# A change to a kernel

A Trainium2 kernel in Tile. Each change is traced through the code before it is run; then its result is given, and at the end why.

## The inputs

From the reference program:

~~~python
D_MODEL = 1024
BATCH = 1
SEQ = 512
DEPTH = 1
CTX_LEN = 256
GRID_W = 64
CHUNK = 64
N_DIR = 2
GLA_HEADS = 4
GLA_DK = 64
GLA_DV = 128
GLA_RANK = 16
GLA_TAU = 16.0
GLA_QK = GLA_HEADS * GLA_DK
GLA_V = GLA_HEADS * GLA_DV
GDN_HEADS = 4
GDN_DK = 128
GDN_DV = 128
GDN_QK = GDN_HEADS * GDN_DK
GDN_V = GDN_HEADS * GDN_DV
CONV_K = 3
CONV_CH = 2 * GDN_QK + GDN_V
EPS = 1e-6
SPLIT_SIZES = (GLA_QK, GLA_QK, GLA_V, GLA_V, N_DIR * GLA_RANK,
               GDN_QK, GDN_QK, GDN_V, GDN_V, N_DIR * GDN_HEADS, N_DIR * GDN_HEADS,
               2 * D_MODEL)
D_IN = sum(SPLIT_SIZES)
DEPTH_2 = 2
HEAD_DIM = 64
NSA_HEADS = 4
NSA_KV_HEADS = 1
CMP_LEN = 32
CMP_STRIDE = 16
CMP_HIDDEN = 128
SEL_BLOCK = 64
SEL_TOP = 16
NSA_WINDOW = 512
MLA_HEADS = 4
MLA_Q_RANK = 256
MLA_KV_RANK = 128
MLA_NOPE = 64
MLA_ROPE = 32
MLA_V = 64
ROPE_THETA = 10000.0
SWA_HEADS = 8
SWA_KV_HEADS = 1
SWA_WINDOW = 128
REL_BUCKETS = 32
REL_MAX_DIST = 512
N_BIAS_HEADS = NSA_HEADS + SWA_HEADS
NEG = -1e30
def setup_inputs(seed=0):
    out = dict(first_inputs(seed))
    for name, value in second_inputs(seed + 1).items():
        if name != "x":
            out[name + "_2"] = value
    return out
def setup_inputs(seed=0):
    import zlib
    import numpy as np
    out = dict(_drawn_inputs(seed))
    spreads = {}
    factors = {'c_ctx': 2.693,
     'gla_ub': 5.999,
     'gla_onorm': 4.464,
     'gdn_onorm': 4.427,
     'b_gate': 4.251,
     'mla_q_norm_2': 3.016,
     'swa_sinks_2': 6.147}
    for name, (base, spread) in spreads.items():
        noise = np.random.default_rng([zlib.crc32(name.encode()), seed]).standard_normal(out[name].shape)
        drawn = base * np.exp(spread * noise) if base else spread * noise
        out[name] = __import__('jax').numpy.asarray(drawn.astype(out[name].dtype))
    for name, factor in factors.items():
        out[name] = (out[name] * factor).astype(out[name].dtype)
    return out
~~~

## The kernel

This version passes the check below. Parts that the changes do not touch are left out, as marked.

~~~python
import math
from contextlib import ExitStack
from itertools import zip_longest
import numpy as np
import concourse.bass as bass
import concourse.tile as tile
from concourse import mybir
F32 = mybir.dt.float32
F32R = mybir.dt.float32r
I32 = mybir.dt.int32
AF = mybir.ActivationFunctionType
ALU = mybir.AluOpType
AX = mybir.AxisListType
PSUM = bass.MemoryType.PSUM
DRAM = bass.MemoryType.DRAM
P = 128
D = 1024
KT = D // P
T = 512
TC = 256
TA = T + TC
NT = T // P
NTC = TC // P
EPS = 1e-6
NEG = -1e30
X0 = TC
def const_tables():
    c = {}
    s, t = np.arange(P)[:, None], np.arange(64)[None, :]
    m = s % 64
    c["mx_f"] = np.where(t < m, 0.0, -NEG)
    c["mx_b"] = np.where(t > m, 0.0, -NEG)
    c["mn_f"] = np.where(m <= t, 0.0, NEG)
    c["mn_b"] = np.where(m >= t, 0.0, NEG)
    t = np.arange(P)[None, :]
    c["lev"] = (s // 64 == t // 64) & (s // 32 != t // 32)
    c["blk4"] = s // 32 == np.arange(4)[None]
    c["blk2"] = m // 32 == np.arange(2)[None]
    return {k: np.ascontiguousarray(v, np.float32) for k, v in c.items()}
def const_tables_gla():
    c = {}
    s, t = np.arange(P)[:, None], np.arange(P)[None, :]
    c["diag2"] = 2.0 * np.eye(P)
    for m in (64, 32, 16, 8, 4, 2, 1):
        c[f"gl{m}"] = (s // (2 * m) == t // (2 * m)) & (s // m != t // m)
    return {k: np.ascontiguousarray(v, np.float32) for k, v in c.items()}
def const_tables_tri():
    c = {}
    s, t = np.arange(P)[:, None], np.arange(P)[None, :]
    same = s // 64 == t // 64
    c["tri_f"] = same & (s <= t)
    c["tri_b"] = same & (s >= t)
    c["tri_a"] = same
    return {k: np.ascontiguousarray(v, np.float32) for k, v in c.items()}
def t5_bucket(d):
    d = np.maximum(d, 0)
    large = 16 + (np.log(np.maximum(d, 1).astype(np.float32) / np.float32(16))
                  / np.float32(math.log(512 / 16)) * np.float32(16)).astype(np.int32)
    return np.where(d < 16, d, np.minimum(large, 31))
def const_tables_2():
    c = {}
    for name, top, window in (("hot", 511, T), ("hots", 255, P)):
        y = np.arange(top + P + 1)
        dist = top - y
        ok = (dist >= 0) & (dist < window)
        a = np.zeros((P, y.size))
        a[t5_bucket(dist), y] = ok
        a[32] = np.where(ok, 0.0, NEG)
        c[name] = a
    hot = {k: np.ascontiguousarray(v, np.float32) for k, v in c.items()}
    c = {}
    i = np.arange(P)
    c["causal"] = np.concatenate([np.zeros((P, T - P)), np.where(i[None] <= i[:, None], 0.0, NEG)], axis=1)
    c["late"] = np.repeat((i >= 31)[:, None].astype(float), 4, 1)
    inv = np.float32(10000.0) ** (-np.arange(16, dtype=np.float32) / np.float32(16))
    ang = inv[:, None] * np.arange(T, dtype=np.float32)[None]
    rope = np.zeros((P, T))
    rope[64:80] = rope[80:96] = np.cos(ang)
    rope[96:112] = -np.sin(ang)
    rope[112:128] = np.sin(ang)
    c["rope"] = rope
    return {k: np.ascontiguousarray(v, np.float32) for k, v in c.items()}, hot
def packed(tables):
    at, n = {}, 0
    for name, v in tables.items():
        at[name] = (n, v.shape[1])
        n += v.shape[1]
    return at, n
TABLES = (const_tables(), *const_tables_2(), const_tables_gla(), const_tables_tri())
BANKS = {"mm": "A", "sm": "EBB", "cm0": "AC", "cm1": "A", "tr": "D", "f": "B", "b": "C", "o": "D", "g": "E",
         "st": "BBCCDE", "s": "B", "ot": "C", "oo": "DE", "nv": "A", "nk": "A", "nc": "B", "nq": "A", "ng": "A", "lq": "A", "lk": "A", "gb": "AABBCCDE", "sq": "A", "mp": "AABC", "gp": "A", "lx": "AE", "ly": "B", "gt": "B", "fa": "A", "fb": "A", "fc": "A", "mt": "D", "ga": "A", "ro": "AABBCCDE"}
class K:
    def __init__(self, tc, ins, ctx, dbg=None):
        self.tc, self.nc, self.ins, self.ctx = tc, tc.nc, ins, ctx
        self.dbg = dbg or (lambda *a: None)
        self.n = 0
        self.flip = 0
        self.tables = {}
        self.turn = {}
    def pool(self, name, bufs=1, space=None, stack=None, side=None):
        kw = {} if space is None else {"space": space}
        if side:
            kw["side"] = side
        return (stack or self.ctx).enter_context(self.tc.tile_pool(name=name, bufs=bufs, **kw))
    def t(self, pool, shape, dt=F32, tag=None, bufs=None):
        self.n += 1
        kw = {} if bufs is None else {"bufs": bufs}
        return pool.tile(list(shape), dt, tag=tag or f"t{self.n}", name=f"{tag or 't'}_{self.n}", **kw)
    def one(self, stack, shape, dt=F32, side=None):
        self.n += 1
        return self.t(self.pool(f"p{self.n}", stack=stack, side=side), shape, dt)
    def ps(self, name="sm"):
        self.turn[name] = self.turn.get(name, -1) + 1
        tags = BANKS[name]
        tag = tags[self.turn[name] % len(tags)]
        return self.t(self.psum, [P, 512], F32, tag=tag, bufs=1 + (tag in "ABC"))
    def load_tables(self, which, stack=None, side=None, rows=P, t=None):
        at, n = packed(TABLES[which])
        if t is None:
            t = self.t(self.pool(f"tables{which}", stack=stack, side=side), [P, n], F32)
        self.nc.sync.dma_start(t[:rows], self.ins[f"const{which}"][:rows])
        self.tables.update({name: t[:, a:a + m] for name, (a, m) in at.items()})
    def const(self, name):
        return self.tables[name]
def mm(k, out, lhsT, rhs, start=True, stop=True, **kw):
    return k.nc.tensor.matmul(out, lhsT, rhs, start=start, stop=stop, **kw)
def tr(k, out, in_):
    return k.nc.tensor.transpose(out, in_, k.ident[:in_.shape[0], :in_.shape[0]])
def flat(ap):
    names = " ".join(f"d{i}" for i in range(len(ap.shape)))
    return ap.rearrange(f"{names} -> ({names})") if len(ap.shape) > 1 else ap
def bc(ap, shape):
    return ap.to_broadcast(shape)
def split(k, raw, hi, lo):
    k.nc.scalar.copy(hi, raw)
    k.flip += 1
    eng = k.nc.gpsimd if k.flip % 2 else k.nc.vector
    eng.tensor_tensor(lo, raw, hi.bitcast(F32), op=ALU.subtract)
class Weights:
    def __init__(self, k, src, pieces, kt=KT, width=P):
        w = src.rearrange("(kt p) n -> p kt n", p=P)
        self.per = max(1, 512 // width)
        self.tiles = []
        gaps, at0 = [], 0
        for at, n in sorted((at, n) for _, n, at in pieces) + [(width, 0)]:
            if at > at0:
                gaps.append((at0, at))
            at0 = at + n
        for k0 in range(0, kt, self.per):
            n = min(self.per, kt - k0)
            raw, hi, lo = (k.t(k.wpool, [P, n, width], dt, tag=tag, bufs=k.w_bufs)
                           for tag, dt in (("wraw", F32), ("whi", F32R), ("wlo", F32R)))
            for g0, g1 in gaps:
                k.nc.gpsimd.memset(raw[:, :, g0:g1], 0.0)
            for col, m, at in pieces:
                k.nc.sync.dma_start(raw[:, :, at:at + m], w[:, k0:k0 + n, col:col + m])
            split(k, raw, hi, lo)
            self.tiles.append((hi, lo))
    def __call__(self, kt, c0, n):
        return [x[:, kt % self.per, c0:c0 + n] for x in self.tiles[kt // self.per]]
def three(k, out, a, b, first, last):
    (ahi, alo), (bhi, blo) = a, b
    mm(k, out, ahi, bhi, start=first, stop=False)
    mm(k, out, ahi, blo, start=False, stop=False)
    mm(k, out, alo, bhi, start=False, stop=last)
def project(k, w, h, n=T, c0=0, tag="mm", step=T):
    ps = k.ps(tag)
    m = h[0].shape[1]
    for a in range(0, n, step):
        b = min(a + step, n)
        for kt in range(m):
            three(k, ps[:, a:b], w(kt, c0, P), [x[:, kt, a:b] for x in h], kt == 0, kt == m - 1)
    return ps[:, :n]
def by_tokens(k, w, h, tt, n, ps=None, kts=range(KT)):
    ps = k.ps("mm") if ps is None else ps
    for kt in kts:
        three(k, ps[:, :n], [x[:, kt, tt * P:tt * P + P] for x in h], w(kt, 0, n), kt == 0, kt == KT - 1)
    return ps[:, :n]
def power(k, out, x, scale, eps):
    nc = k.nc
    nc.vector.tensor_scalar(out, x, scale, eps, op0=ALU.mult, op1=ALU.add)
    nc.gpsimd.tensor_tensor(out, out, k.mhalf[:out.shape[0], :out.shape[1]], op=ALU.pow)
def rms_rows(k, pool, x, n, tag):
    nc = k.nc
    junk = k.t(pool, [P, n], F32, tag="junk", bufs=2)
    ss = k.t(pool, [P, 1], F32, tag=tag + "ss", bufs=4)
    nc.scalar.activation(junk, x, AF.Square, accum_out=ss)
    r = k.t(pool, [P, 1], F32, tag=tag + "r", bufs=4)
    power(k, r, ss, 1.0 / n, EPS)
    return r
def setup(k):
    nc = k.nc
    k.cpool = k.pool("consts")
    k.dram = k.pool("dram", space=DRAM)
    k.psum = k.pool("psum", space=PSUM)
    k.wpool = k.pool("w")
    k.w_bufs = 4
    k.ident = k.t(k.cpool, [P, P], F32)
    k.mhalf = k.t(k.cpool, [P, 32], F32)
    nc.vector.memset(k.mhalf, -0.5)
    k.ones = k.t(k.cpool, [P, P], F32)
    nc.vector.memset(k.ones, 1.0)
def load_vectors(k, stack):
    nc, ins, pool = k.nc, k.ins, k.cpool
    first = [("c", "c", 8), ("c_ctx", "c_ctx", 8)]
# ... lines 206 to 209 left out
    k.vec = {}
# ... lines 211 to 213 left out
        st = k.t(tmp, [P, P])
# ... lines 215 to 220 left out
        ps = k.ps("st")
# ... lines 222 to 232 left out
def modulate(k, hx, hc, lhs, tab, tri, room):
    nc, ins = k.nc, k.ins
    V, A, G = nc.vector, nc.scalar, nc.gpsimd
# ... lines 236 to 256 left out
        for kt in range(KT):
# ... lines 258 to 270 left out
                ps = k.ps("st")
# ... lines 272 to 276 left out
        ps = k.ps("st")
# ... lines 278 to 287 left out
        for v, src, (hi, lo) in ((1, cT, hc), (0, xT, hx)):
# ... lines 289 to 293 left out
def silu2(k, out, x, tmp=None):
    tmp = out if tmp is None else tmp
    k.nc.scalar.activation(tmp, x, AF.Tanh, scale=0.5)
    k.nc.vector.scalar_tensor_tensor(out, tmp, 1.0, x, op0=ALU.add, op1=ALU.mult)
def first_block(k, es):
    spill = {n: k.t(k.dram, [m, P, T], F32) for n, m in (("ma", 8), ("bg", 4), ("mb", 8))}
    spill["gt"] = k.t(k.dram, [2, 512], F32)
    win = k.ins["w_in"][0]
    with ExitStack() as e0:
        rq = k.t(k.cpool, [P, NT, 4], F32)
        op = k.pool("o", stack=e0, side="right")
        with ExitStack() as e1:
            hx = [k.one(e1, [P, KT, T], F32R) for _ in range(2)]
            big = k.pool("fb", stack=e1)
            tab = k.t(big, [P, packed(TABLES[0])[1]])
            s = {"kn": k.t(big, [P, 6, 4, P], F32), "v": k.t(big, [P, 6, 4, P], F32),
                 "kc": k.t(big, [P, 4, TC], F32), "kq": k.t(big, [P, 4, 8, P], F32), "rq": rq}
            oa = k.t(op, [P, NT, 4, P], F32, tag="o", bufs=1)
            with ExitStack() as e2:
                hc = [k.one(e2, [P, KT, TC], F32R) for _ in range(2)]
                tri = k.one(e2, [P, 3 * P])
                lhs = k.t(big, [P, KT, 2], F32)
                modulate(k, hx, hc, lhs, tab, tri, [s[n] for n in ("kn", "v", "kq")])
                with ExitStack() as e3:
                    bias_rows(k, e3)
                k.dbg("hx_hi", hx[0].bitcast(F32))
                k.dbg("hx_lo", hx[1].bitcast(F32))
                cp = k.pool("conv", stack=e2)
                with ExitStack() as e3:
                    k.load_tables(3, e3, side="right")
                    lp = k.pool("gla", stack=e3, side="right")
                    gates = small_block(k, big, lp, win, hx, hc)
                    gla(k, lp, win, hx, hc, gates, oa, 0)
                    convs(k, cp, win, hx, hc, 0, s)
                    gla(k, lp, win, hx, hc, gates, oa, 1)
                    k.dbg("oa", oa)
                convs(k, cp, win, hx, hc, 1, s)
            gp = k.pool("gdnp", stack=e1, side="right")
            gc = k.pool("gdnc", stack=e1, side="right")
            fp = k.pool("fill", stack=e1)
            ya = [k.one(e1, [P, 4, T], F32R) for _ in range(2)]
            gla_out(k, fp, win, hx, oa, ya)
            ob = k.t(op, [P, NT, 4, P], F32, tag="o", bufs=1)
            units = [gdn_prepare(k, gp, gc, gates, pp, s) for pp in range(2)]
            for pp in [0, 1, 0, 1, 0, 1]:
                ready = next(units[pp])
                if ready:
                    units[pp] = ready
            gdn_chains(k, gp, gc, gates, s, units, ob)
            fillers(k, fp, win, hx, lhs, ya, spill)
            k.dbg("rq", rq)
            k.dbg("ob", ob)
        x = k.t(k.pool("x", stack=es), [P, NT, D], F32)
        k.lpool = k.pool("layer", stack=es)
        k.nc.sync.dma_start(x, k.ins["x"][0].rearrange("(t p) d -> p t d", p=P))
        merge(k, ob, rq, spill, x)
    return x
def residual_gate(k, pool, lhs, spill):
    nc = k.nc
    ps = k.ps("mm")
    for kt in range(KT):
        for j in range(2):
            w = k.t(k.wpool, [P, 512], F32, tag="wraw", bufs=k.w_bufs)
            nc.sync.dma_start(w, k.ins["w_mod"][0, kt * P:(kt + 1) * P, 2 * D + 512 * j:2 * D + 512 * j + 512])
            mm(k, ps[32 * j:32 * j + 2], lhs[:, kt], w, kt == 0, kt == KT - 1)
    y = k.t(pool, [P, T], F32, tag="fill", bufs=2)
    for j in range(2):
        nc.vector.tensor_copy(y[32 * j:32 * j + 1], ps[32 * j:32 * j + 1])
        nc.sync.dma_start(spill["gt"][j:j + 1], y[32 * j:32 * j + 1])
def fillers(k, pool, win, hx, lhs, ya, spill):
    nc = k.nc
    for b in range(4):
        y = k.t(pool, [P, T], F32, tag="fill", bufs=2)
        silu2(k, y, project(k, Weights(k, win, [(3104 + P * b, P, 0)]), hx, T, tag='fa', step=256))
        nc.sync.dma_start(spill["bg"][b], y)
    for b in range(16):
        if b == 12:
            residual_gate(k, pool, lhs, spill)
        y = k.t(pool, [P, T], F32, tag="fill", bufs=2)
        ps = project(k, Weights(k, win, [(3632 + P * b, P, 0)]), hx, T, tag='fb', step=256)
        nc.scalar.activation(y, ps, AF.Tanh, bias=k.bgate2[:, b:b + 1], scale=0.5)
        if b < 8:
            if b % 2 == 0:
                w = Weights(k, k.ins["w_gla_out"][0], [(P * b, 256, 0)], kt=4, width=256)
            ps = project(k, w, ya, T, b % 2 * P, tag='fc', step=256)
            nc.vector.scalar_tensor_tensor(y, y, 1.0, ps, op0=ALU.add, op1=ALU.mult)
            nc.sync.dma_start(spill["ma"][b], y)
        else:
            nc.sync.dma_start(spill["mb"][b - 8], y)
def rows_out(k, mT, src, done):
    for c in range(0, D, 256):
        w = Weights(k, src, [(c, 256, 0)], width=256)
        ps = [k.ps("ro")[:, :256] for _ in range(NT)]
        for kt in (range(8),):
            for tt in range(NT):
                by_tokens(k, w, mT, tt, 256, ps[tt], kt)
        for tt in range(NT):
            done(tt, c, ps[tt])
def merge(k, ob, rq, spill, x):
    nc, ins = k.nc, k.ins
    V, A, G = nc.vector, nc.scalar, nc.gpsimd
    with ExitStack() as es:
        yb = [k.one(es, [P, 4, T], F32R) for _ in range(2)]
        mT = [k.one(es, [P, KT, T], F32R) for _ in range(2)]
        gt, bm, fg = (k.one(es, [P, D]) for _ in range(3))
        pool = k.pool("merge", stack=es)
        for pp in range(2):
            heads = slice(2 * pp, 2 * pp + 2)
            ss = k.t(pool, [P, NT, 2], F32, tag="oss", bufs=2)
            r2 = k.t(pool, [P, NT, 2], F32, tag="or2", bufs=2)
            rf = rq[:, :, heads]
            for i in range(8):
                junk = k.t(pool, [P, P], F32, tag="bjunk", bufs=2)
                A.activation(junk, ob[:, i // 2, 2 * pp + i % 2], AF.Square, accum_out=ss[:, i // 2, i % 2:i % 2 + 1])
            V.tensor_tensor(r2, rf, rf, op=ALU.mult)
            V.tensor_tensor(ss, ss, r2, op=ALU.mult)
            power(k, ss.rearrange("p t h -> p (t h)"), ss.rearrange("p t h -> p (t h)"), 1.0 / P, EPS)
            V.tensor_tensor(ss, ss, rf, op=ALU.mult)
            V.tensor_tensor(ob[:, :, heads], ob[:, :, heads], bc(ss[:, :, :, None], [P, NT, 2, P]), op=ALU.mult)
            for h in (2 * pp, 2 * pp + 1):
                y = k.t(pool, [P, T], F32, tag="y", bufs=3)
                nc.sync.dma_start(y, spill["bg"][h])
                ps = k.ps("mt")
                for i in range(NT):
                    tr(k, ps[:, i * P:(i + 1) * P], ob[:, i, h])
                y4, p4 = (a.rearrange("p (i u j) -> p i u j", u=2, j=64) for a in (y, ps))
                for u in range(2):
                    V.scalar_tensor_tensor(y4[:, :, u], p4[:, :, 1 - u], k.vec["gdn_onorm"][:, 0:1], y4[:, :, u],
                                           op0=ALU.mult, op1=ALU.mult)
                split(k, y, yb[0][:, h], yb[1][:, h])
        nc.sync.dma_start(gt, flat(spill["gt"]).partition_broadcast(P))
        nc.sync.dma_start(bm, ins["b_mod"][0, 2 * D:].partition_broadcast(P))
        nc.sync.dma_start(fg, ins["final_g"].partition_broadcast(P))
        V.tensor_tensor(gt, gt, bm, op=ALU.add)
        V.tensor_scalar(gt, gt, 0.25, None, op0=ALU.mult)
        for b2 in range(4):
            w = Weights(k, ins["w_gdn_out"][0], [(256 * b2, 256, 0)], kt=4, width=256)
            for u in range(2):
                b = 2 * b2 + u
                g, m = (k.t(pool, [P, T], F32, tag=tag, bufs=3) for tag in "gm")
                nc.sync.dma_start(g, spill["mb"][b])
                nc.sync.dma_start(m, spill["ma"][b])
                ps = project(k, w, yb, T, u * P, tag='mp')
                V.scalar_tensor_tensor(g, g, 1.0, ps, op0=ALU.add, op1=ALU.mult)
                G.tensor_tensor(m, m, g, op=ALU.add)
                split(k, m, mT[0][:, b], mT[1][:, b])
        sq = k.t(pool, [P, NT, 4], F32)
        def done(tt, c, ps):
            t = k.t(pool, [P, 256], F32, tag="rt", bufs=2)
            V.tensor_tensor(t, ps, gt[:, c:c + 256], op=ALU.mult)
            xs = x[:, tt, c:c + 256]
            (V if c == D - 256 else G).tensor_tensor(xs, xs, t, op=ALU.add)
            A.activation(t, xs, AF.Square, accum_out=sq[:, tt, c // 256:c // 256 + 1])
            if c == D - 256:
                r = k.t(pool, [P, 1], F32, tag="mr", bufs=4)
                V.tensor_reduce(r, sq[:, tt], op=ALU.add, axis=AX.X)
                power(k, r, r, 1.0 / D, EPS)
                V.scalar_tensor_tensor(x[:, tt], x[:, tt], r, fg, op0=ALU.mult, op1=ALU.mult)
        rows_out(k, mT, ins["w_o"][0], done)
def gla_out(k, pool, win, hx, oa, ya):
    nc = k.nc
    V, A, G = nc.vector, nc.scalar, nc.gpsimd
    junk = k.t(pool, [P, T], F32, tag="fill", bufs=2)[:, :P]
    ss = k.t(pool, [P, 16], F32)
    for i in range(16):
        A.activation(junk, oa[:, i // 4, i % 4], AF.Square, accum_out=ss[:, i:i + 1])
# ... lines 460 to 465 left out
        ps = k.ps("gt")
# ... lines 467 to 470 left out
def softplus_tail(k, u, e):
    nc = k.nc
    for a, b in zip(u, e):
        nc.vector.scalar_tensor_tensor(b, a, -1.0, a, op0=ALU.mult, op1=ALU.max)
    for b in e:
        nc.scalar.activation(b, b, AF.Exp, scale=-1.0)
    for b in e:
        nc.scalar.activation(b, b, AF.Ln, bias=1.0)
def small_block(k, pool, lpool, win, hx, hc):
    nc, ins = k.nc, k.ins
    V, A, G = nc.vector, nc.scalar, nc.gpsimd
# ... lines 482 to 497 left out
    ps = k.ps()
# ... lines 499 to 503 left out
    V.tensor_scalar(beta, beta, 0.5, 0.5, op0=ALU.mult, op1=ALU.add)
# ... lines 505 to 509 left out
    V.scalar_tensor_tensor(u, u, 0.0, e, op0=ALU.max, op1=ALU.add)
# ... lines 511 to 515 left out
    ps = k.ps()
# ... lines 517 to 529 left out
    V.tensor_tensor(ekl, tot, gam, op=ALU.subtract)
    V.tensor_scalar(ekl, ekl, 0.0, None, op0=ALU.min)
# ... lines 532 to 547 left out
        ps = k.ps()
# ... lines 549 to 555 left out
def gla(k, pool, win, hx, hc, g, oa, b):
    nc, ins = k.nc, k.ins
    V, A, G = nc.vector, nc.scalar, nc.gpsimd
# ... lines 559 to 569 left out
        V.scalar_tensor_tensor(gg[d], gg[d], 0.0, cum[d], op0=ALU.min, op1=ALU.subtract)
# ... lines 571 to 574 left out
    G.tensor_tensor(cum[1], cum[1], gg[1], op=ALU.subtract)
# ... lines 576 to 584 left out
    A.activation(qT, project(k, w, hx, T, tag='ga'), AF.Copy, scale=0.125)
# ... lines 586 to 589 left out
        A.copy(v[:, t].rearrange("p h e -> p (h e)"), by_tokens(k, w, h, tt, 256, k.ps('ga')[:, :256]))
# ... lines 591 to 600 left out
        G.tensor_tensor(e, e, kT, op=ALU.mult)
# ... lines 602 to 613 left out
    st = k.t(pool, [P, NT, 2, P], F32, tag="ast", bufs=1)
# ... lines 615 to 683 left out
        ps = k.ps()
# ... lines 685 to 689 left out
def conv_block(k, pool, win, hx, hc, blk, y, out, bank):
    nc = k.nc
    V, A, G = nc.vector, nc.scalar, nc.gpsimd
# ... lines 693 to 712 left out
    ps = project(k, w, hx, T, tag=bank, step=256).rearrange("p (r c) -> p r c", c=64)
    A.copy(pad[:, 1:9, 1:65], ps)
    def tap(j):
        return pad[:, j // 3:j // 3 + 8, j % 3:j % 3 + 64], k.conv[:, j, blk:blk + 1]
    acc = y[:, -T:].rearrange("p (r c) -> p r c", c=64)
    part = k.t(pool, [P, T], F32, tag="th", bufs=1).rearrange("p (r c) -> p r c", c=64)
    A.activation(acc, ps, AF.Copy, scale=tap(4)[1])
# ... lines 720 to 732 left out
        V.scalar_tensor_tensor(acc, src, c, acc, op0=ALU.mult, op1=ALU.add)
    V.tensor_tensor(acc, acc, part, op=ALU.add)
# ... lines 735 to 738 left out
def by_tile(ap):
    return ap.rearrange("p (t a) (b j) -> p t (a b) j", a=2, b=2)
def convs(k, pool, win, hx, hc, pp, s):
    nc = k.nc
    V, A, G = nc.vector, nc.scalar, nc.gpsimd
    kn, v, kc, kq, rq = (s[n] for n in ("kn", "v", "kc", "kq", "rq"))
    for hd in (2 * pp, 2 * pp + 1):
        y = k.t(pool, [P, TA], F32, tag="y", bufs=2)
        conv_block(k, pool, win, hx, hc, 4 + hd, y, None, f"cm{pp}")
        rk = k.t(pool, [P, 6], F32, tag="rk", bufs=2)
        for a, n in ((0, 2), (2, 4)):
            ps = k.ps("tr")
            for t in range(n):
                tr(k, ps[:, t * P:(t + 1) * P], y[:, (a + t) * P:(a + t + 1) * P])
            for t in range(n):
                junk = k.t(pool, [P, P], F32, tag="sq", bufs=1)
                A.activation(junk, ps[:, t * P:(t + 1) * P], AF.Square, accum_out=rk[:, a + t:a + t + 1])
            power(k, rk[:, a:a + n], rk[:, a:a + n], 1.0, 4 * EPS)
            V.tensor_tensor(kn[:, a:a + n, hd], ps[:, :n * P].rearrange("p (t d) -> p t d", d=P),
                            bc(rk[:, a:a + n, None], [P, n, P]), op=ALU.mult)
            ps = k.ps("tr")
            for t in range(n):
                tr(k, ps[:, t * P:(t + 1) * P], kn[:, a + t, hd])
            if a:
                A.copy(by_tile(kq[:, hd])[:, :, 0:4:3],
                       ps.rearrange("p (t u j) -> p t u j", u=2, j=64))
            else:
                A.copy(kc[:, hd], ps[:, :n * P])
    for hd in (2 * pp, 2 * pp + 1):
        y = k.t(pool, [P, TA], F32, tag="y", bufs=2)
        conv_block(k, pool, win, hx, hc, 8 + hd, y, None, f"cm{pp}")
        for a, n in ((0, 2), (2, 4)):
            ps = k.ps("tr")
            for t in range(n):
                tr(k, ps[:, t * P:(t + 1) * P], y[:, (a + t) * P:(a + t + 1) * P])
            A.activation(v[:, a:a + n, hd], ps[:, :n * P].rearrange("p (t d) -> p t d", d=P), AF.Copy, scale=0.5)
    for hd in (2 * pp, 2 * pp + 1):
        y = k.t(pool, [P, TA], F32, tag="y", bufs=2)
        q = by_tile(kq[:, hd])[:, :, 1:3].rearrange("p t u j -> p t (u j)")
        conv_block(k, pool, win, hx, None, hd, y[:, :T], q, f"cm{pp}")
        ps = k.ps("tr")
        for t in range(NT):
            sq = k.t(pool, [P, P], F32, tag="sq", bufs=1)
            A.activation(sq, q[:, t], AF.Square)
            mm(k, ps[:, t:t + 1], sq, k.ones[:, 0:1])
        r = k.t(pool, [P, NT], F32, tag="rqh", bufs=2)
        power(k, r, ps[:, :NT], 1.0, 4 * EPS)
        for u in range(2):
            G.tensor_scalar(rq[64 - 64 * u:128 - 64 * u, :, hd], r[64 * u:64 * u + 64], 128.0 ** -0.5, 0.0,
                            op0=ALU.mult, op1=ALU.add)
def gdn_prepare(k, pool, late, g, pp, s):
    nc = k.nc
    V, A, G = nc.vector, nc.scalar, nc.gpsimd
    kc, kq = s["kc"], s["kq"]
    tags = ('g', 'f', 'b') if pp == 0 else ('tr', 'g')
    at = [0]
    def ps_(early=False):
        at[0] += 1
        return k.ps(tags[0] if early else tags[at[0] % len(tags)])
    def part(u):
        return slice(64 * u, 64 * u + 64)
    hv = "p (h t j) -> p h t j"
    KK = k.t(pool, [P, 2, 6, 64], F32, tag="KK", bufs=1)
    KQ = k.t(pool, [P, 2, 4, 64], F32, tag="KQ", bufs=1)
    ps = ps_(True)
    pv = ps[:, :256].rearrange(hv, h=2, t=2)
    for h in range(2):
        for c in range(4):
            kk = kc[:, 2 * pp + h, 64 * c:64 * c + 64]
            mm(k, pv[part(c % 2), h, c // 2], kk, kk)
    A.copy(KK[:, :, :2], pv)
    for tp in range(2):
        ps = ps_(True)
# ... lines 812 to 817 left out
        for u in range(2):
            A.copy(KK[part(u), :, 2 + 2 * tp:4 + 2 * tp], pv[part(u), :, :, 64 * u:64 * u + 64])
            V.tensor_copy(KQ[part(u), :, 2 * tp:2 * tp + 2], pv[part(u), :, :, 64 - 64 * u:128 - 64 * u])
    AT = k.t(pool, [P, 2, 2, 4, 64], F32, tag="AT", bufs=2)
    Ls = []
    lraw = k.t(k.dram, [2, P, 768], F32, tag="lraw", bufs=2)
    def each(name, d):
        return bc(g[name][:, :, 4 * d + 2 * pp:4 * d + 2 * pp + 2].rearrange("p t h -> p h t")[:, :, :, None],
                  [P, 2, 6, 64])
    for d in range(2):
        row = k.t(pool, [P, 2, 6, 64], F32, tag="row", bufs=2)
        for u in range(2):
            nc.sync.dma_start(row[part(u)].rearrange("p h t j -> p (h t j)"),
                              flat(g["rows"][u, 4 * d + 2 * pp:4 * d + 2 * pp + 2]).partition_broadcast(64))
        V.tensor_tensor(row, row, each("gam", d), op=ALU.subtract)
        L = k.t(pool, [P, 2, 6, 64], F32, tag="L", bufs=4)
        V.tensor_tensor(L.rearrange("p h t j -> p (h t) j"), row.rearrange("p h t j -> p (h t) j"),
                        bc(k.const("mx_" + "fb"[d])[:, None], [P, 12, 64]), op=ALU.max)
        A.activation(L, L, AF.Exp, scale=-1.0)
        G.tensor_tensor(L, L, each("beta", d), op=ALU.mult)
        V.tensor_tensor(L, L, KK, op=ALU.mult)
# ... lines 839 to 844 left out
    N = 112
    lt = k.t(pool, [N, 32, 32], F32, tag="lt", bufs=1)
    X = k.t(pool, [N, 32, 32], F32, tag="X", bufs=1)
# ... lines 848 to 883 left out
    TT = k.t(pool, [P, 2, 2, 6, 64], F32, tag="TT", bufs=2)
    for d in range(2):
        G.tensor_tensor(TT[:, d].rearrange("p h t (b j) -> p (h t) b j", b=2),
                        bc(cmp[1][:, d, :, None, :], [P, 12, 2, 32]),
                        bc(k.const("blk2")[:, None, :, None], [P, 12, 2, 32]), op=ALU.mult)
    for tp in range(3):
        ts = slice(2 * tp, 2 * tp + 2)
        for d in range(2):
            Tm, B = (z.rearrange("p (a b) -> p a b", b=P)
                     for z in k.t(late, [P, 2, 512], F32, tag="TmB", bufs=2).rearrange("p a b -> a p b"))
            for h in range(2):
                G.tensor_tensor(Tm[:, 2 * h:2 * h + 2].rearrange("p t (q j) -> p t q j", q=4),
                                bc(cmp[0][:, d, 6 * h + 2 * tp:6 * h + 2 * tp + 2, None, :], [P, 2, 4, 32]),
                                bc(k.const("blk4")[:, None, :, None], [P, 2, 4, 32]), op=ALU.mult)
                V.tensor_tensor(B[:, 2 * h:2 * h + 2].rearrange("p t (u j) -> p t u j", u=2),
                                bc(Ls[d][:, h, ts, None, :], [P, 2, 2, 64]),
                                bc(k.const("lev").rearrange("p (u j) -> p u j", u=2)[:, None], [P, 2, 2, 64]),
                                op=ALU.mult)
            yps = ps_()[:, :256].rearrange("p (n j) -> p n j", j=64)
            for n in range(4):
                mm(k, yps[:, n], B[:, n], TT[:, d, n // 2, 2 * tp + n % 2])
            Y = k.t(late, [P, 4, 64], F32, tag="Y", bufs=2)
            A.copy(Y, yps)
            d2 = ps_()[:, :256].rearrange("p (n j) -> p n j", j=64)
            for n in range(4):
                mm(k, d2[:, n], Tm[:, n], Y[:, n])
            V.tensor_tensor(TT[:, d, :, ts], TT[:, d, :, ts], d2.rearrange("p (h t) j -> p h t j", h=2),
                            op=ALU.subtract)
            bt = g["beta"][:, ts, 4 * d + 2 * pp:4 * d + 2 * pp + 2].rearrange("p t h -> p h t")
            G.tensor_tensor(TT[:, d, :, ts], TT[:, d, :, ts], bc(bt[:, :, :, None], [P, 2, 2, 64]), op=ALU.mult)
    k.dbg(f"TT{pp}", TT)
    yield TT, AT
def gdn_chains(k, early, pool, g, s, units, ob):
    nc = k.nc
    V, A, G = nc.vector, nc.scalar, nc.gpsimd
    kn, v, kc, kq = (s[n] for n in ("kn", "v", "kc", "kq"))
    order = {"f": list(range(12)), "b": [3, 2, 1, 0] + list(range(11, 3, -1))}
    state = {}
    turn = {(0, name): [k.t(pool, [P, 2, P], F32) for _ in range(2)] for name in "fb"}
    kk, kv = (k.t(early, [P, n, 2, P], F32, tag=tag, bufs=1) for n, tag in ((3, "KK"), (2, "KQ")))
    turn[1, "f"] = [kk[:, 0], kk[:, 1]]
    turn[1, "b"] = [kv[:, 0], kv[:, 1]]
    def two(ps):
        return ps[:, :2 * P].rearrange("p (h e) -> p h e", h=2)
    def chunk(pp, step, d, name):
        TT, AT = units[pp]
        heads = slice(2 * pp, 2 * pp + 2)
        c = order[name][step]
        tl, u = c // 2, c % 2
        xi = tl - 2
        part = slice(64 * u, 64 * u + 64)
        qpart = slice(64 - 64 * u, 128 - 64 * u)
        hh = slice(4 * d + 2 * pp, 4 * d + 2 * pp + 2)
        r, vn = (k.t(pool, [P, 2, P], F32, tag=f"{tag}{pp}{name}", bufs=1) for tag in "rv")
        Sn = turn[pp, name][step % 2]
        if step > 0:
            S = state[pp, name]
            if step < 11:
                G.tensor_tensor(Sn, S, bc(g["egl"][:, u, tl, hh, None], [P, 2, P]), op=ALU.mult)
            ps = two(k.ps(name))
            for h in range(2):
# ... lines 945 to 966 left out
        ps = two(k.ps(name))
# ... lines 968 to 995 left out
        for _ in zip_longest(*(chunk(pp, step - 4 * pp, d, name) for pp in range(2) for d, name in enumerate("fb")
                               if 0 <= step - 4 * pp < 12)):
            pass
def second_block(k, x, out):
    with ExitStack() as es:
        k.load_tables(1, es)
        bias, sbias = load_bias(k, k.pool("bias", stack=es))
        pool = k.pool("b2", stack=es)
        for l in range(2):
            layer(k, pool, l, x, bias, sbias, out if l == 1 else None)
            k.dbg(f"x{l}", x)
def bias_rows(k, es):
    nc, ins = k.nc, k.ins
    tp = k.pool("biast", stack=es)
    k.load_tables(2, es, rows=33)
    rb = k.t(tp, [12, 32], F32)
    nc.scalar.dma_start(rb, ins["rel_bias_2"])
    lhs = k.t(tp, [33, 12], F32)
    nc.vector.memset(lhs, 1.0)
    ps = k.ps()
# ... lines 1016 to 1020 left out
        row = k.t(tp, [8, T + P], F32)
# ... lines 1022 to 1032 left out
def load_bias(k, pool):
    out = []
    for many, nh, width in k.bias_dram:
        t = k.t(pool, [P, nh, width], F32)
        k.nc.sync.dma_start(t, bass.AP(tensor=many.tensor, offset=many.offset + P - 1,
                                       ap=[[width + P - 1, P], [P * (width + P), nh], [1, width]]))
        out.append(t)
    return out
# ... lines 1041 to 1043 left out
    ss = k.t(k.lpool, [P, 1], F32, tag="ss", bufs=4)
# ... lines 1045 to 1048 left out
        ps = k.ps("ot")
        for j in range(4):
            tr(k, ps[:, j * P:(j + 1) * P], xn[:, (a + j) * P:(a + j + 1) * P])
        ps = ps.rearrange("p (j t) -> p j t", t=P)
        hi, lo = (d[:, a:a + 4, tt * P:(tt + 1) * P] for d in dst)
        nc.scalar.copy(hi, ps)
        nc.vector.tensor_tensor(lo, ps, hi.bitcast(F32), op=ALU.subtract)
def layer(k, pool, l, x, bias, sbias, out):
    nc, ins = k.nc, k.ins
    V, A, G = nc.vector, nc.scalar, nc.gpsimd
    win = ins["w_in_2"][l]
    def parts():
        return [k.t(k.lpool, [P, KT, T], F32R, tag=f"h{u}", bufs=1) for u in range(2)]
# ... lines 1062 to 1077 left out
    sq = k.t(pool, [P, NT, 4], F32, tag="osq", bufs=1)
    def done(tt, c, ps):
        V.tensor_tensor(u[tt][:, c:c + 256], ps, gs[1][:, c:c + 256], op=ALU.mult)
        junk = k.t(pool, [P, 256], F32, tag="cjunk", bufs=1)
        A.activation(junk, ps, AF.Square, accum_out=sq[:, tt, c // 256:c // 256 + 1])
        if c == D - 256:
            ss = k.t(pool, [P, 1], F32, tag="ss", bufs=4)
            V.tensor_reduce(ss, sq[:, tt], op=ALU.add, axis=AX.X)
            power(k, ss, ss, 1.0 / D, 4 * EPS)
            V.scalar_tensor_tensor(x[:, tt], u[tt], ss, x[:, tt], op0=ALU.mult, op1=ALU.add)
            if out is not None:
                nc.sync.dma_start(out[tt * P:(tt + 1) * P], x[:, tt])
    rows_out(k, mT, ins["w_out_2"][l], done)
def rotated(k, pool, ps):
    V = k.nc.vector
    rope = k.const("rope")
    a, b = (k.t(pool, [P, T], F32, tag="w2k", bufs=2)[:96] for _ in range(2))
    V.tensor_tensor(a[64:], ps[64:96], rope[64:96], op=ALU.mult)
    V.tensor_tensor(b[64:], ps[96:], rope[96:], op=ALU.mult)
    V.tensor_tensor(a[64:], a[64:], b[64:], op=ALU.add)
    return a
def compress(k, pool, l, kv):
    nc, ins = k.nc, k.ins
    V, A, G = nc.vector, nc.scalar, nc.gpsimd
    pos = k.t(pool, [32, P], F32, tag="pos", bufs=1)
    nc.scalar.dma_start(pos, flat(ins["cmp_pos_2"][l]).rearrange("(r p) -> r p", p=P))
    ps = k.ps("ot")
# ... lines 1105 to 1131 left out
        ps = k.ps("ot")
# ... lines 1133 to 1137 left out
    ps = k.ps("s")
# ... lines 1139 to 1141 left out
    ps = k.ps("s")
# ... lines 1143 to 1145 left out
def gate_block(k, win, h, blk, mix):
    w = Weights(k, win, [(1708 + P * blk, P, 0)])
    silu2(k, mix[blk], project(k, w, h, tag='gb'))
def gated(k, blk, o, mix):
    k.nc.vector.tensor_tensor(mix[blk], mix[blk], o, op=ALU.mult)
def stacked(k, dst, ps, u, scale):
    a, b = (slice(64 * v, 64 * v + 64) for v in (u, 1 - u))
    k.nc.scalar.activation(dst[a], ps[a], AF.Copy, scale=scale)
    k.nc.vector.scalar_tensor_tensor(dst[b], ps[a], scale, dst[a].bitcast(F32), op0=ALU.mult, op1=ALU.subtract)
def doubled(k, hi, lo, ps, u):
    a, b = (slice(64 * v, 64 * v + 64) for v in (u, 1 - u))
    for c in (a, b):
        k.nc.scalar.copy(hi[c], ps[a])
    for c in (a, b):
        k.nc.vector.tensor_tensor(lo[c], ps[a], hi[a].bitcast(F32), op=ALU.subtract)
def scores(k, pool, pairs, mask, scale, first, acc):
    n = pairs[0][1].shape[1]
    ps = k.ps("s")
    for j, (qT, kT) in enumerate(pairs):
        mm(k, ps[:, :n], qT, kT, j == 0, j == len(pairs) - 1)
    X = k.t(pool, [P, T], F32, tag="X", bufs=6)
    k.nc.vector.tensor_tensor_reduce(X[:, :n], ps[:, :n], mask, scale=-scale, scalar=first, op0=ALU.add,
                                     op1=ALU.min, accum_out=acc)
    return X[:, :n]
def soft(k, X, acc, total):
    k.nc.scalar.activation(X, X, AF.Exp, bias=acc, scale=-1.0, accum_out=total)
def values(k, pool, o, X, norm, v, first, last):
    k.nc.vector.tensor_scalar(X, X, norm, None, op0=ALU.mult)
    n = X.shape[1] // P
    ps = k.ps("ot")
    for j in range(n):
        tr(k, ps[:, j * P:(j + 1) * P], X[:, j * P:(j + 1) * P])
    pt = k.t(pool, [P, T], F32, tag="pt", bufs=3)
    k.nc.scalar.copy(pt[:, :n * P], ps[:, :n * P])
    for j in range(n):
        mm(k, o, v(j), pt[:, j * P:(j + 1) * P], first and j == 0, last and j == n - 1)
def nsa(k, pool, l, win, h, bias, mix):
    nc, ins = k.nc, k.ins
    V, A, G = nc.vector, nc.scalar, nc.gpsimd
# ... lines 1185 to 1187 left out
        A.copy(v[:, tt], by_tokens(k, w, h, tt, 256, k.ps('nv')[:, :256]))
    k.ckv = v[:, :, P:]
    ps = project(k, Weights(k, win, [(384, 64, 0), (512, 64, 64)]), h, tag='nk')
# ... lines 1191 to 1196 left out
        ps = project(k, Weights(k, win, [(P * b, P, 0)]), h, tag='nq')
# ... lines 1198 to 1201 left out
    ps = k.ps("ot")
# ... lines 1203 to 1209 left out
    V.tensor_scalar(gate, gate, 0.5, 0.5, op0=ALU.mult, op1=ALU.add)
    for b in range(2):
        gate_block(k, win, h, b, mix)
        o = k.ps("oo")
        for i in range(NT):
# ... lines 1215 to 1217 left out
            for u in range(2):
# ... lines 1219 to 1224 left out
                X = k.t(pool, [P, 32], F32, tag="Xc", bufs=3)[:, :n]
# ... lines 1226 to 1237 left out
                    V.tensor_tensor(sm[:, 0:1], sm[:, 0:1], k.const("late")[:, :1], op=ALU.mult)
                oo = o[64 * u:64 * u + 64, qs]
                V.tensor_scalar(X, X, sm[:, 0:1], None, op0=ALU.mult)
                ps = k.ps("ot")
# ... lines 1242 to 1249 left out
def latent(k, pool, l, win, h, mix):
    nc, ins = k.nc, k.ins
    V, A, G = nc.vector, nc.scalar, nc.gpsimd
# ... lines 1253 to 1257 left out
        A.copy(cq[:, tt], by_tokens(k, w, h, tt, 256, k.ps('lq')[:, :256]))
# ... lines 1259 to 1267 left out
        ps = k.ps("ot")
# ... lines 1269 to 1280 left out
    ps = project(k, Weights(k, win, [(1580, 64, 0), (1036, 32, 64), (1052, 16, 96), (1036, 16, 112)]), h, tag='lk')
# ... lines 1282 to 1285 left out
    for b in range(2):
        o = k.ps("oo")
# ... lines 1288 to 1291 left out
            ps = k.ps("lx")
# ... lines 1293 to 1295 left out
            ps = k.ps("lx")
# ... lines 1297 to 1302 left out
        ps = k.ps("ly")
# ... lines 1304 to 1307 left out
        for i in range(NT):
            qs = slice(i * P, (i + 1) * P)
            for u in range(2):
                mx = k.t(pool, [P, 1], F32, tag="mx", bufs=4)
                sm = k.t(pool, [P, 1], F32, tag="sum", bufs=4)
                X = scores(k, pool, [(qf[:, u, qs], kf[:, u, :(i + 1) * P])],
# ... lines 1314 to 1318 left out
def sliding(k, pool, l, win, h, sbias, mix):
    nc, ins = k.nc, k.ins
    V, A, G = nc.vector, nc.scalar, nc.gpsimd
# ... lines 1322 to 1324 left out
    for b in range(4):
        o = k.ps("oo")
        q = k.t(pool, [P, 2, T], F32R, tag="sq", bufs=1)
        ps = project(k, Weights(k, win, [(1068 + P * b, P, 0)]), h, tag='sq')
# ... lines 1329 to 1331 left out
        for i in range(NT):
# ... lines 1333 to 1338 left out
            for u in range(2):
# ... lines 1340 to 1342 left out
                X = scores(k, pool, [(q[:, u, qs], k.ck[0][:, ks]), (q[hs, u, qs], k.ck[1][hs, ks])],
# ... lines 1344 to 1354 left out
_NAMES = ['x', 'c', 'ctx', 'c_ctx', 'w_mod', 'b_mod', 'norm_g', 'w_in', 'gla_up', 'gla_ub', 'gla_onorm',
# ... lines 1356 to 1358 left out
def extra_inputs():
    c = {f"const{i}": np.concatenate(list(t.values()), axis=1) for i, t in enumerate(TABLES)}
    return {"ident": np.eye(P, dtype=np.float32), **c}
def body(tc, ins, out, dbg=None):
    with ExitStack() as es:
        k = K(tc, ins, es, dbg)
        setup(k)
        x = first_block(k, es)
        k.dbg("xf", x)
        second_block(k, x, out)
def kernel(**inputs):
# ... lines 1370 to 1374 left out
    ins = {n: nc.dram_tensor(n, a.shape, mybir.dt.from_np(a.dtype), kind="ExternalInput").ap()
           for n, a in arrays.items()}
    out = nc.dram_tensor("out", (1, T, D), F32, kind="ExternalOutput").ap()
# ... lines 1378 to 1382 left out
~~~

## The check

Each version is built for the chip and then run in the instruction-level simulator with its race detector on. The run must end, and the outputs must be finite and agree with the reference within bounds. A version can fail by a data race, a semaphore race, a deadlock, NaN or inf, wrong values, a read of memory that it has not written, or a refusal by the build. The simulator fills memory that was never written with NaN and refuses most reads of bytes that still belong to an earlier tile. Tile gives a tile its slot at its first write; tiles of one tag take their slots in the order in which the code first writes them, while other ready work may be reordered; a deadlock over slots is found when the kernel is built. The race detector takes semaphore waits and drains, with what follows from them, as order. Queue order serves between TensorE's matmuls and transposes, except in the row-tile case below; on another engine it does not order a compute instruction's write after an earlier compute instruction's read, whatever the distance. It also counts as data races, when nothing orders them, two engines on one PSUM bank and 32-partition quadrant, reads included; two matmuls from different row tiles of one tiling mode into one bank and quadrant; and two Pool instructions in which different Q7 cores both read or both write the same 16 partitions, the cores being counted from each operand's start partition. A wait on an engine's compute instruction covers its earlier compute instructions. Most reads of SBUF or PSUM bytes last written under another tensor's name are refused, padding included.

## Change 1, to the kernel above

~~~diff
--- before.py
+++ after.py
@@ -165,11 +165,12 @@
     mm(k, out, alo, bhi, start=False, stop=last)
 def project(k, w, h, n=T, c0=0, tag="mm", step=T):
     ps = k.ps(tag)
-    m = h[0].shape[1]
+    h = [x if isinstance(x, list) else [x[:, kt] for kt in range(x.shape[1])] for x in h]
+    m = len(h[0])
     for a in range(0, n, step):
         b = min(a + step, n)
         for kt in range(m):
-            three(k, ps[:, a:b], w(kt, c0, P), [x[:, kt, a:b] for x in h], kt == 0, kt == m - 1)
+            three(k, ps[:, a:b], w(kt, c0, P), [x[kt][:, a:b] for x in h], kt == 0, kt == m - 1)
     return ps[:, :n]
 def by_tokens(k, w, h, tt, n, ps=None, kts=range(KT)):
     ps = k.ps("mm") if ps is None else ps
@@ -328,7 +329,7 @@
                     gla(k, lp, win, hx, hc, gates, oa, 1)
                     k.dbg("oa", oa)
                 convs(k, cp, win, hx, hc, 1, s)
-            gp = k.pool("gdnp", stack=e1, side="right")
+            gp = k.pool("gdnp", stack=e0, side="right")
             gc = k.pool("gdnc", stack=e1, side="right")
             fp = k.pool("fill", stack=e1)
             ya = [k.one(e1, [P, 4, T], F32R) for _ in range(2)]
@@ -339,14 +340,16 @@
                 ready = next(units[pp])
                 if ready:
                     units[pp] = ready
-            gdn_chains(k, gp, gc, gates, s, units, ob)
+            gdn_chains(k, gc, gates, s, units, ob)
+            gdn_gates(k, fp, win, hx, spill)
+            yb = gdn_gated(k, gp, gc, ob, rq, spill)
             fillers(k, fp, win, hx, lhs, ya, spill)
             k.dbg("rq", rq)
             k.dbg("ob", ob)
         x = k.t(k.pool("x", stack=es), [P, NT, D], F32)
         k.lpool = k.pool("layer", stack=es)
         k.nc.sync.dma_start(x, k.ins["x"][0].rearrange("(t p) d -> p t d", p=P))
-        merge(k, ob, rq, spill, x)
+        merge(k, yb, spill, x)
     return x
 def residual_gate(k, pool, lhs, spill):
     nc = k.nc
@@ -360,12 +363,14 @@
     for j in range(2):
         nc.vector.tensor_copy(y[32 * j:32 * j + 1], ps[32 * j:32 * j + 1])
         nc.sync.dma_start(spill["gt"][j:j + 1], y[32 * j:32 * j + 1])
-def fillers(k, pool, win, hx, lhs, ya, spill):
+def gdn_gates(k, pool, win, hx, spill):
     nc = k.nc
     for b in range(4):
         y = k.t(pool, [P, T], F32, tag="fill", bufs=2)
         silu2(k, y, project(k, Weights(k, win, [(3104 + P * b, P, 0)]), hx, T, tag='fa', step=256))
         nc.sync.dma_start(spill["bg"][b], y)
+def fillers(k, pool, win, hx, lhs, ya, spill):
+    nc = k.nc
     for b in range(16):
         if b == 12:
             residual_gate(k, pool, lhs, spill)
@@ -389,42 +394,47 @@
                 by_tokens(k, w, mT, tt, 256, ps[tt], kt)
         for tt in range(NT):
             done(tt, c, ps[tt])
-def merge(k, ob, rq, spill, x):
+def gdn_gated(k, pool, small, ob, rq, spill):
+    nc = k.nc
+    V, A, G = nc.vector, nc.scalar, nc.gpsimd
+    hi = [k.t(pool, [P, 768], F32R, tag="L", bufs=4)[:, :T] for _ in range(4)]
+    lo = [t[:, T * u:T * u + T] for t in (k.t(pool, [P, D], F32R, tag=tag, bufs=1) for tag in ("lt", "X")) for u in range(2)]
+    for pp in range(2):
+        heads = slice(2 * pp, 2 * pp + 2)
+        ss, r2 = (k.t(small, [P, NT, 2], F32, tag=tag, bufs=2) for tag in ("oss", "or2"))
+        rf = rq[:, :, heads]
+        V.tensor_tensor(r2, rf, rf, op=ALU.mult)
+        for i in (1, 2, 0, 3):
+            for h in range(2):
+                junk = k.t(small, [P, 256], F32, tag="Y", bufs=2)[:, :P]
+                A.activation(junk, ob[:, i, 2 * pp + h], AF.Square, accum_out=ss[:, i, h:h + 1])
+        V.tensor_tensor(ss, ss, r2, op=ALU.mult)
+        power(k, ss.rearrange("p t h -> p (t h)"), ss.rearrange("p t h -> p (t h)"), 1.0 / P, EPS)
+        V.tensor_tensor(ss, ss, rf, op=ALU.mult)
+        V.tensor_tensor(ob[:, :, heads], ob[:, :, heads], bc(ss[:, :, :, None], [P, NT, 2, P]), op=ALU.mult)
+        for h in (2 * pp, 2 * pp + 1):
+            y = k.t(pool, [P, 768], F32, tag="row", bufs=2)[:, :T]
+            nc.sync.dma_start(y, spill["bg"][h])
+            ps = k.ps("mt")
+            for i in range(NT):
+                tr(k, ps[:, i * P:(i + 1) * P], ob[:, i, h])
+            y4, p4 = (a.rearrange("p (i u j) -> p i u j", u=2, j=64) for a in (y, ps))
+            for u in range(2):
+                V.scalar_tensor_tensor(y4[:, :, u], p4[:, :, 1 - u], k.vec["gdn_onorm"][:, 0:1], y4[:, :, u],
+                                       op0=ALU.mult, op1=ALU.mult)
+            split(k, y, hi[h], lo[h])
+    return hi, lo
+def merge(k, yb, spill, x):
     nc, ins = k.nc, k.ins
     V, A, G = nc.vector, nc.scalar, nc.gpsimd
     with ExitStack() as es:
-        yb = [k.one(es, [P, 4, T], F32R) for _ in range(2)]
         mT = [k.one(es, [P, KT, T], F32R) for _ in range(2)]
-        gt, bm, fg = (k.one(es, [P, D]) for _ in range(3))
+        gt, fg = (k.one(es, [P, D]) for _ in range(2))
         pool = k.pool("merge", stack=es)
-        for pp in range(2):
-            heads = slice(2 * pp, 2 * pp + 2)
-            ss = k.t(pool, [P, NT, 2], F32, tag="oss", bufs=2)
-            r2 = k.t(pool, [P, NT, 2], F32, tag="or2", bufs=2)
-            rf = rq[:, :, heads]
-            for i in range(8):
-                junk = k.t(pool, [P, P], F32, tag="bjunk", bufs=2)
-                A.activation(junk, ob[:, i // 2, 2 * pp + i % 2], AF.Square, accum_out=ss[:, i // 2, i % 2:i % 2 + 1])
-            V.tensor_tensor(r2, rf, rf, op=ALU.mult)
-            V.tensor_tensor(ss, ss, r2, op=ALU.mult)
-            power(k, ss.rearrange("p t h -> p (t h)"), ss.rearrange("p t h -> p (t h)"), 1.0 / P, EPS)
-            V.tensor_tensor(ss, ss, rf, op=ALU.mult)
-            V.tensor_tensor(ob[:, :, heads], ob[:, :, heads], bc(ss[:, :, :, None], [P, NT, 2, P]), op=ALU.mult)
-            for h in (2 * pp, 2 * pp + 1):
-                y = k.t(pool, [P, T], F32, tag="y", bufs=3)
-                nc.sync.dma_start(y, spill["bg"][h])
-                ps = k.ps("mt")
-                for i in range(NT):
-                    tr(k, ps[:, i * P:(i + 1) * P], ob[:, i, h])
-                y4, p4 = (a.rearrange("p (i u j) -> p i u j", u=2, j=64) for a in (y, ps))
-                for u in range(2):
-                    V.scalar_tensor_tensor(y4[:, :, u], p4[:, :, 1 - u], k.vec["gdn_onorm"][:, 0:1], y4[:, :, u],
-                                           op0=ALU.mult, op1=ALU.mult)
-                split(k, y, yb[0][:, h], yb[1][:, h])
         nc.sync.dma_start(gt, flat(spill["gt"]).partition_broadcast(P))
-        nc.sync.dma_start(bm, ins["b_mod"][0, 2 * D:].partition_broadcast(P))
+        nc.sync.dma_start(fg, ins["b_mod"][0, 2 * D:].partition_broadcast(P))
+        V.tensor_tensor(gt, gt, fg, op=ALU.add)
         nc.sync.dma_start(fg, ins["final_g"].partition_broadcast(P))
-        V.tensor_tensor(gt, gt, bm, op=ALU.add)
         V.tensor_scalar(gt, gt, 0.25, None, op0=ALU.mult)
         for b2 in range(4):
             w = Weights(k, ins["w_gdn_out"][0], [(256 * b2, 256, 0)], kt=4, width=256)
@@ -798,8 +808,8 @@
     def part(u):
         return slice(64 * u, 64 * u + 64)
     hv = "p (h t j) -> p h t j"
-    KK = k.t(pool, [P, 2, 6, 64], F32, tag="KK", bufs=1)
-    KQ = k.t(pool, [P, 2, 4, 64], F32, tag="KQ", bufs=1)
+    KK = k.t(late, [P, 2, 6, 64], F32, tag="KK", bufs=1)
+    KQ = k.t(late, [P, 2, 4, 64], F32, tag="KQ", bufs=1)
     ps = ps_(True)
     pv = ps[:, :256].rearrange(hv, h=2, t=2)
     for h in range(2):
@@ -913,14 +923,14 @@
             G.tensor_tensor(TT[:, d, :, ts], TT[:, d, :, ts], bc(bt[:, :, :, None], [P, 2, 2, 64]), op=ALU.mult)
     k.dbg(f"TT{pp}", TT)
     yield TT, AT
-def gdn_chains(k, early, pool, g, s, units, ob):
+def gdn_chains(k, pool, g, s, units, ob):
     nc = k.nc
     V, A, G = nc.vector, nc.scalar, nc.gpsimd
     kn, v, kc, kq = (s[n] for n in ("kn", "v", "kc", "kq"))
     order = {"f": list(range(12)), "b": [3, 2, 1, 0] + list(range(11, 3, -1))}
     state = {}
     turn = {(0, name): [k.t(pool, [P, 2, P], F32) for _ in range(2)] for name in "fb"}
-    kk, kv = (k.t(early, [P, n, 2, P], F32, tag=tag, bufs=1) for n, tag in ((3, "KK"), (2, "KQ")))
+    kk, kv = (k.t(pool, [P, n, 2, P], F32, tag=tag, bufs=1) for n, tag in ((3, "KK"), (2, "KQ")))
     turn[1, "f"] = [kk[:, 0], kk[:, 1]]
     turn[1, "b"] = [kv[:, 0], kv[:, 1]]
     def two(ps):
~~~

### Trace

1. Hunks in order.
 - `project`: `h` becomes two lists of per-`kt` slices, sliced `[:, a:b]` afterwards.
 - `first_block`: pool `gdnp` moves from stack `e1` to `e0`, still on the right side.
 - `first_block` calls: `gdn_chains` loses an argument; `gdn_gates` and `gdn_gated` run before `fillers`; `merge` takes `yb`.
 - `fillers` is split; the four `bg` blocks (tag `fill`, bank A) go to `gdn_gates`.
 - `gdn_gated` is new: tags `L`, `lt`, `X`, `row` in `gp`; `oss`, `or2`, `Y` in `gc`; bank D through `mt`.
 - `merge`: loses `yb`, `bm` and the head loop; `fg` holds `b_mod` first, then `final_g`.
 - `gdn_prepare` and `gdn_chains`: `KK` and `KQ` move from `gp` to `gc`.

2. `project`. For `hx`, `x` is a tile [128, 8, 512], not a list, so `x[:, kt]` gives eight [128, 512] slices and `m = 8`. With `step=256`, the trips are a=0 and a=256, and `x[kt][:, 256:512]` names the bytes of the old `x[:, kt, 256:512]`. For `ya`, m=4. For the new `yb = (hi, lo)`, a tuple of two lists, both pass through unchanged and `m = len(h[0]) = 4`; `w` in `merge` has `kt=4, width=256`, so `per = 2` and kt 0..3 uses tiles 0, 0, 1, 1. First and last flags stay kt==0 and kt==3. Equal in value.

3. Pool lifetime. Does opening `gdnp` on `e0` break the stacking? The right side holds `o`, then `gdnp`, then `gdnc`. At the close of `e1` only `gdnc` leaves the right side and it is on top; on the left `ya`, `fill`, `fb` and `hx` leave in reverse. Afterwards `x` and `layer` open on `es`, left. At the close of `e0`, `gdnp` then `o` leave. The old code already closed right-side `o` while the later left-side `x` stayed open, so the sides are separate stacks. `merge` lies inside `e0`, so `hi` and `lo` are still owned while its matmuls read them.

4. Tags of `hi`. `L` was [P, 2, 6, 64] = 768 words, bufs=4, two tiles per unit, hence four tiles in all. `hi` asks four more of 768 words, sliced to 512. Each first write is `k.nc.scalar.copy(hi, raw)` in order h = 0, 1, 2, 3, and needs the release of one old `L`. The last printed reader of an `L` is the `B` multiply through `Ls`, if `Ls` holds those tiles (the lines filling it are left out); `units` finish before the chains in code order. No old `L` depends on `hi`, so no cycle.

5. Tags of `lo`. `for t in (...) for u in range(2)` draws one tile per tag: `lt` gives heads 0 and 1 at columns 0:512 and 512:1024, `X` gives heads 2 and 3. Old shape [112, 32, 32] is 1024 words per partition, the new one 1024 words on 128 partitions; SBUF allocation reserves all partitions, so the slot holds it. `split` writes all 128 partitions and 512 columns of each half before `three` reads them. Columns 512:768 of `hi` are never read. No foreign bytes are met.

6. `y` with tag `row`: 768 words, bufs=2, sliced to 512. Four heads: head 0 slot, head 1 slot, head 2 needs the release of head 0 or head 1, whose last reader is in either case the `lo` subtraction in `split`, which depends on nothing later. The DMA fills 512 columns and the rearranges see exactly [128, 4, 2, 64].

7. `bg` order. `gdn_gates` writes `spill["bg"][b]` for b = 0..3 before `gdn_gated` reads `spill["bg"][h]`. Two DMAs are unordered by queue, as the Trainium skill's DMA page says; a completion wait is needed. `bg` is a DRAM tile from `k.dram`, so the write-read dependency is tracked and given a semaphore. Closed on that tile.

8. Statistics. `r2` first, then eight Square activations per `pp`, i in (1, 2, 0, 3), h in 0, 1, into `ss[:, i, h:h+1]`: all 8 columns written before `V.tensor_tensor(ss, ss, r2)`. `junk` of tag `Y` is 256 words, bufs=2, 128 written and none read. `power` receives [128, 8]; `mhalf` is 32 wide; the Pool operand lies in SBUF, legal. The scaling then writes `ob` in place, per head pair, before the transposes. Same arithmetic as the removed loop. `oss` and `or2` are two tiles each at bufs=2, so no slot wait at all.

9. PSUM. `mt` is bank tag D, one buffer. Users before it in code (`tr`, `o`, `st`) end before it; within the loop head 1's transposes wait for head 0's two `scalar_tensor_tensor` reads. These reads have one PSUM input, `p4`, with the scalar and `y4` in SBUF, so the one-PSUM-input limit of VectorE in the Trainium skill's PSUM page holds. `fillers` uses A, B and other tags. `fa`, `mt` are single-letter names, and `K.ps` counts turns per name, so the turns of `st`, `sm` and `gb` are not shifted.

10. `fill` and weight slots. `gdn_gates` makes four `fill` tiles, each ended by its DMA; `gdn_gated` uses none; `fillers` then continues. `k.flip` alternates as before between Pool and VectorE, with full-partition operands from partition 0, so each Q7 core keeps its own 16 partitions.

11. `KK` and `KQ` in `late`. 768 and 512 words in `gdn_prepare`; `[P, 3, 2, P]` = 768 and `[P, 2, 2, P]` = 512 in `gdn_chains`. Both functions receive `gc`, so the tags still match and the total of the two pools is unchanged in `e1`. The chain tiles die with `gc`, and `gdn_gated` does not read them. The middle of `gdn_chains` is left out; `early` could only be missed there if an unseen line named it, and no printed line does.

12. `merge` and `fg`. DMA of `b_mod` into `fg`, `V.tensor_tensor(gt, gt, fg)`, then DMA of `final_g` into `fg`. The second DMA must wait for that VectorE read; both touch one tile, so the write-after-read edge is recorded. `done` reads `fg` only after. `gt` is `gt + b_mod`, times 0.25, as before.

13. Space in `merge`. Gone: 16 KiB of `yb`, 4 of `bm`, 6 of `y`, 1 of `bjunk`. Added: `gdnp`, whose printed tags are AT 8, row 6, L 12, lt 4, X 4, TT 12, about 46 KiB, plus tiles in omitted lines. Resident besides: `w` 24, `x` 16, `mT` 32, `gt` and `fg` 8, `g` and `m` 12, `rt` 2, `o` 8, and `layer` at 32 for `h0`, `h1` plus unseen tiles. The printed sum is about 180 KiB of about 208, consts aside; the rest is in omitted lines, so no total can be formed. In `e1` growth is the small `oss` and `or2` tiles only.

14. Weighing. No read precedes its writer, slots release in code order, and values match the removed loop. The riskiest new access is `project` in `merge` reading `hi` and `lo` out of `gdnp` slots after `e1` has closed; it is closed by `stack=e0`. The residual doubt is the SBUF total in `merge`, which would appear as a build refusal. The forecast is a pass.

Verdict before the run: it passes the check (chance of passing: 77 in 100).

### Result

The version passed the check.

## Why change 1 passed

A near version produced NaN or inf:

~~~text
NonfiniteError: t_5_72 has 65536 nan elements, 100%
~~~

From that version to this one:

~~~diff
--- before.py
+++ after.py
@@ -89,5 +89,5 @@
 TABLES = (const_tables(), *const_tables_2(), const_tables_gla(), const_tables_tri())
 BANKS = {"mm": "A", "sm": "EBB", "cm0": "AC", "cm1": "A", "tr": "D", "f": "B", "b": "C", "o": "D", "g": "E",
-         "st": "BBCCDE", "s": "B", "ot": "C", "oo": "DE", "nv": "A", "nk": "A", "nc": "B", "nq": "A", "ng": "A", "lq": "A", "lk": "A", "gb": "AABBCCDE", "sq": "A", "mp": "AABC", "gp": "A", "lx": "AE", "ly": "B", "gt": "B", "fa": "A", "fb": "A", "fc": "A", "mt": "E", "ga": "A", "ro": "AABBCCDE"}
+         "st": "BBCCDE", "s": "B", "ot": "C", "oo": "DE", "nv": "A", "nk": "A", "nc": "B", "nq": "A", "ng": "A", "lq": "A", "lk": "A", "gb": "AABBCCDE", "sq": "A", "mp": "AABC", "gp": "A", "lx": "AE", "ly": "B", "gt": "B", "fa": "A", "fb": "A", "fc": "A", "mt": "D", "ga": "A", "ro": "AABBCCDE"}
 class K:
     def __init__(self, tc, ins, ctx, dbg=None):
@@ -342,4 +342,5 @@
                     units[pp] = ready
             gdn_chains(k, gc, gates, s, units, ob)
+            gdn_gates(k, fp, win, hx, spill)
             yb = gdn_gated(k, gp, gc, ob, rq, spill)
             fillers(k, fp, win, hx, lhs, ya, spill)
@@ -363,5 +364,5 @@
         nc.vector.tensor_copy(y[32 * j:32 * j + 1], ps[32 * j:32 * j + 1])
         nc.sync.dma_start(spill["gt"][j:j + 1], y[32 * j:32 * j + 1])
-def fillers(k, pool, win, hx, lhs, ya, spill):
+def gdn_gates(k, pool, win, hx, spill):
     nc = k.nc
     for b in range(4):
@@ -369,4 +370,6 @@
         silu2(k, y, project(k, Weights(k, win, [(3104 + P * b, P, 0)]), hx, T, tag='fa', step=256))
         nc.sync.dma_start(spill["bg"][b], y)
+def fillers(k, pool, win, hx, lhs, ya, spill):
+    nc = k.nc
     for b in range(16):
         if b == 12:
~~~

`gdn_gated` fills `y` with `nc.sync.dma_start(y, spill["bg"][h])`. The only printed writer of that DRAM tile is `nc.sync.dma_start(spill["bg"][b], y)`. The change moves the reader ahead of `fillers`, where the writer used to be, so it holds only because `gdn_gates(k, fp, win, hx, spill)` is called first.

In the near version the four-block loop still stood in `fillers`, after `gdn_gated`. The reads then precede every write in code order. Tile derives its dependencies from the accesses in the order traced, so nothing could make a read wait for a later write.

The message fits. `K.t` numbers tiles: `ident` 1, `mhalf` 2, `ones` 3, `ma` 4, `bg` 5, so `t_5` is the `bg` spill. The 65536 elements are one [128, 512] block of its four, entirely never-written NaN.

The deciding rule is write before read in code order. It comes from the code, with the check's statement that unwritten memory holds NaN. With the writer first, the DMA pair still needs a completion wait, since the Trainium skill's DMA page says a shared queue does not order them. Tile's tracking of `bg` supplies it, and the run passed.

On a chip. No chip run of this version is shown, and a pass in the simulator leaves that open.

The trace in hindsight. Step 7 decided it: writes of `bg` for b = 0..3 come before the reads. Step 14 ranks the `hi`/`lo` reads in `merge` as riskiest, although the near version broke at `bg`.

Step 9 is false twice. "`fillers` uses A, B and other tags": `fb`, `fc` and `mm` in `residual_gate` all map to bank A alone. "`fa`, `mt` are single-letter names": the names have two letters, and their bank strings `A` and `D` have one.

Step 13's sum of 180 KiB recounts correctly. It could not be completed because of left-out lines; the pass settles that the build found space. Step 4 (`Ls`) and step 11 (`early`) also rested on left-out lines, and the pass settles both for the build.

To carry over. When a consumer of a spilled DRAM tile is moved earlier, check that the code issuing the writes to that tile moved ahead of it too; Tile orders a read only after writes already traced.
